# A change to a kernel

A Trainium2 kernel in raw Bass. Each change is traced through the code before it is run; then its result is given, and at the end why.

## The inputs

From the reference program:

~~~python
D_MODEL = 1024
BATCH = 1
SEQ = 256
DEPTH = 2
CHUNK = 64
N_MIXERS = 2
LRU_WIDTH = D_MODEL
LRU_BLOCKS = 8
LRU_BLOCK = LRU_WIDTH // LRU_BLOCKS
CONV_WIDTH = 4
LRU_C = 8.0
FOX_HEADS = 16
FOX_HEAD_DIM = D_MODEL // FOX_HEADS
Q_BLOCK = 2 * CHUNK
D_FF = 7 * D_MODEL // 2
N_EXPERTS = 8
TOP_K = 2
RMS_EPS = 1e-6
N_LRU = (DEPTH + 1) // 2
N_FOX = DEPTH // 2
N_DENSE = (DEPTH + 1) // 2
N_MOE = DEPTH // 2
kernel_name = "hybrid_rglru_fox_moe_trunk"
_drawn_inputs = setup_inputs
def setup_inputs(seed: int = 0) -> dict:
    key = jax.random.key(seed)
    ks = jax.random.split(key, 24)
    f32 = jnp.float32
    nrm = lambda k, shape, s: jax.random.normal(k, shape, f32) * s
    D = D_MODEL
    u = jax.random.uniform(ks[8], (N_LRU, LRU_WIDTH), f32, minval=0.9, maxval=0.999)
    a0 = u ** (1.0 / LRU_C)
    log_lambda = jnp.log(a0) - jnp.log1p(-a0)
    return {
        "x": nrm(ks[0], (BATCH, SEQ, D), 1.0),
        "norm_mix": 1.0 + nrm(ks[1], (DEPTH, D), 0.01),
        "norm_ffn": 1.0 + nrm(ks[2], (DEPTH, D), 0.01),
        "lru_w_in": nrm(ks[3], (N_LRU, D, 2 * LRU_WIDTH), D ** -0.5),
        "lru_conv_w": nrm(ks[4], (N_LRU, CONV_WIDTH, LRU_WIDTH), CONV_WIDTH ** -0.5),
        "lru_conv_b": nrm(ks[5], (N_LRU, LRU_WIDTH), 0.01),
        "lru_w_a": nrm(ks[6], (N_LRU, LRU_BLOCKS, LRU_BLOCK, LRU_BLOCK), LRU_BLOCK ** -0.5),
        "lru_b_a": nrm(ks[7], (N_LRU, LRU_WIDTH), 0.01),
        "lru_w_x": nrm(ks[9], (N_LRU, LRU_BLOCKS, LRU_BLOCK, LRU_BLOCK), LRU_BLOCK ** -0.5),
        "lru_b_x": nrm(ks[10], (N_LRU, LRU_WIDTH), 0.01),
        "lru_log_lambda": log_lambda,
        "lru_w_out": nrm(ks[11], (N_LRU, LRU_WIDTH, D), LRU_WIDTH ** -0.5),
        "fox_w_in": nrm(ks[12], (N_FOX, D, 4 * D + FOX_HEADS), D ** -0.5),
        "fox_b_f": jax.random.uniform(ks[13], (N_FOX, FOX_HEADS), f32, minval=1.0, maxval=6.0),
        "fox_q_gain": 1.0 + nrm(ks[14], (N_FOX, FOX_HEAD_DIM), 0.01),
        "fox_k_gain": 1.0 + nrm(ks[15], (N_FOX, FOX_HEAD_DIM), 0.01),
        "fox_w_out": nrm(ks[16], (N_FOX, D, D), D ** -0.5),
        "ffn_w_gate": nrm(ks[17], (N_DENSE, D, D_FF), D ** -0.5),
        "ffn_w_up": nrm(ks[18], (N_DENSE, D, D_FF), D ** -0.5),
        "ffn_w_down": nrm(ks[19], (N_DENSE, D_FF, D), D_FF ** -0.5),
        "moe_router": nrm(ks[20], (N_MOE, D, N_EXPERTS), D ** -0.5),
        "moe_w_gate": nrm(ks[21], (N_MOE, N_EXPERTS, D, D_FF), D ** -0.5),
        "moe_w_up": nrm(ks[22], (N_MOE, N_EXPERTS, D, D_FF), D ** -0.5),
        "moe_w_down": nrm(ks[23], (N_MOE, N_EXPERTS, D_FF, D), D_FF ** -0.5),
    }
def setup_inputs(seed=0):
    import zlib
    import numpy as np
    out = dict(_drawn_inputs(seed))
    spreads = {}
    factors = {'lru_b_a': 8.0, 'lru_b_x': 4.031, 'fox_q_gain': 4.012, 'fox_k_gain': 4.042}
    for name, (base, spread) in spreads.items():
        noise = np.random.default_rng([zlib.crc32(name.encode()), seed]).standard_normal(out[name].shape)
        drawn = base * np.exp(spread * noise) if base else spread * noise
        out[name] = __import__('jax').numpy.asarray(drawn.astype(out[name].dtype))
    for name, factor in factors.items():
        out[name] = (out[name] * factor).astype(out[name].dtype)
    return out
~~~

## The kernel

This version passes the check below. Parts that the changes do not touch are left out, as marked.

~~~python
from contextlib import ExitStack
import concourse.bass as bass
from concourse import mybir
P = 128
D = 1024
KT = D // P
T = 256
TT = T // P
F = 3584
CW = 512
UK = 4
FC = F // CW
H = 16
HD = D // H
# ... lines 15 to 20 left out
HR = 4
LR = 3
RR = 6
FFN_UNITS = FC * 6
# ... lines 25 to 28 left out
N_MOE = N_FOXOUT + 4
# ... lines 30 to 42 left out
PAIR_W = [2 * CW, 2 * CW, 2 * CW, CW]
PAIR_U = [w // CW * 2 for w in PAIR_W]
def group_table(jobs):
    units, place = [], {}
    def stage(kind, p, steps):
        width = D if kind == "D" else PAIR_W[p]
        tiles = UK * CW // width
# ... lines 50 to 68 left out
class Group:
    def __init__(self, kinds, first, groups, i=None):
        self.kinds, self.jobs, self.i, self.m0, self.g0 = kinds, len(kinds), i, first, groups
        self.table, self.place = TABLES[kinds]
    def units(self, n):
        return at(self.m0 + n, 2 * FFN_UNITS, self.i)
    def nth(self, n, per=1):
        return at(per * self.g0 + n, per, self.i)
    def light(self, n, per=1):
# ... lines 78 to 84 left out
FIRST_H = Group("H", N_MOE, 0)
# ... lines 86 to 90 left out
    return EARLY.index(m) if group in (None, FIRST_H) and m in EARLY else None
# ... lines 92 to 96 left out
def hybrid_trunk(nc, x, norm_mix, norm_ffn, lru_w_in, lru_conv_w, lru_conv_b, lru_w_a, lru_b_a, lru_w_x, lru_b_x,
                 lru_log_lambda, lru_w_out, fox_w_in, fox_b_f, fox_q_gain, fox_k_gain, fox_w_out, ffn_w_gate,
                 ffn_w_up, ffn_w_down, moe_router, moe_w_gate, moe_w_up, moe_w_down, out):
    with ExitStack() as ctx:
        def sem(name):
            return ctx.enter_context(nc.semaphore(name))
        def sb(name, shape, dt=F32, where=None):
            return (where or ctx).enter_context(nc.sbuf_tensor(name, shape, dt))
        ps = ctx.enter_context(nc.psum_tensor("ps", [P, 8, CW], F32))
        raw = sb("raw", [P, RR, UK * CW])
        whi = sb("whi", [P, HR, UK * CW], F32R)
        wlo = sb("wlo", [P, LR, UK * CW], F32R)
# ... lines 109 to 111 left out
        with ExitStack() as l3:
            yl_hi, yl_lo = (sb(s, [P, D], F32R, where=l3) for s in ("yl_hi", "yl_lo"))
            xl = sb("xl", [P, KT, P], F32R, where=l3)
# ... lines 115 to 169 left out
        with ExitStack() as a3:
            oT_hi = sb("oT_hi", [P, KT, T], F32R, where=a3)
            oT_lo = sb("oT_lo", [P, KT, T], F32R, where=a3)
            qT = sb("qT", [P, KT, T], where=a3)
            kT = sb("kT", [P, KT, T], where=a3)
            sg = [sb(s, [P, TT, CW], where=a3) for s in ("sg_a", "sg_b")]
# ... lines 176 to 189 stand in the diff
            with ExitStack() as l4:
                gl = sb("gl", [P, 2 * CW], where=l4)
            gl_r = sb("gl_r", [P, 2 * CW], F32R, where=a4)
            S = sb("S", [P, TT, 2 * P], F32R, where=a4)
            ST = sb("ST", [P, 2, T], F32R, where=a4)
            tk = sb("tk", [P, 12, TT, E], where=a4)
            with ExitStack() as e4:
                early_b = sb("early_b", [P, UK * CW], where=e4)
            aTl = sb("aTl", [P, 2, 2 * UK, P], F32R, where=a4)
# ... lines 199 to 203 left out
            ranked = sb("ranked", [P, 6, E], where=a4)
            tab = sb("tab", [P, 5, NC], where=a4)
            cols = sb("cols", [P, 2 * TT, 2], where=a4)
            weight = sb("weight", [P, 2], where=a4)
        probs = [rows3[:, i * 12 * P:(i + 1) * 12 * P].rearrange("p (a k) -> p a k", k=P) for i in range(2)]
        qf = xpad[:, :, 0:T]
        early = [rows3[:, 0:UK * CW], early_b[:]]
        hTf_hi, hTf_lo = (h[:].rearrange("p k t -> p (k t)") for h in (hT_hi, hT_lo))
        xg_hi, xg_lo = (h[:, 0:D].rearrange("p (k s) -> p k s", s=P) for h in (hTf_hi, hTf_lo))
# ... lines 213 to 218 stand in the diff
        LEFT, RIGHT = range(UK), range(UK, KT)
        T_BANK = {"H": (2, 2), "HL": (0, 4)}
        landed = [sem(f"landed{i}") for i in range(RR)]
        hi_done = sem("hi_done")
        lo_done = sem("lo_done")
        used = sem("used")
        x_in, par_in, wax_in, small_in, gb_in = (sem(s) for s in ("x_in", "par_in", "wax_in", "small_in", "gb_in"))
        consts, pow_done, gx_done = sem("consts"), sem("pow_done"), sem("gx_done")
        par_T, xn_T, gate_r, gate_i, f_mm, f_cum, f_T, qk_T, scored, probs_T, pv_done, o_T, routed, slotted = (
            sem(s) for s in ("par_T", "xn_T", "gate_r", "gate_i", "f_mm", "f_cum", "f_T", "qk_T", "scored",
                             "probs_T", "pv_done", "o_T", "routed", "slotted"))
# ... lines 230 to 247 stand in the diff
        m_ylo, m_acc, m_act, m_tlo, m_S, m_xl, m_col, m_fin = (
            sem(s) for s in ("m_ylo", "m_acc", "m_act", "m_tlo", "m_S", "m_xl", "m_col", "m_fin"))
        l_gcopy, l_gsum, l_silu, l_ucopy, l_usum, l_act, l_T, l_thi, l_tlo = (
            sem(s) for s in ("l_gcopy", "l_gsum", "l_silu", "l_ucopy", "l_usum", "l_act", "l_T", "l_thi", "l_tlo"))
        out_done, sumsq_v, par_in2, ff_T = sem("out_done"), sem("sumsq_v"), sem("par_in2"), sem("ff_T")
        left_done = sem("left_done")
        h_f_done, xn_act = sem("h_f_done"), sem("xn_act")
        early_in = [sem(f"early_in{i}") for i in range(len(EARLY))]
# ... lines 256 to 291 left out
        def _(sp):
# ... lines 293 to 296 left out
            for n, (w, rows, col) in enumerate(front_units()):
                if n == RR:
                    sp.wait_ge(used, 1)
                elif n > RR:
                    sp.wait_ge(lo_done, n - RR)
# ... lines 302 to 306 left out
            def expert_load(group, i, experts):
                job, matrix, row, col, width = group.table[i]
                tiles = UK * CW // width
# ... lines 310 to 313 left out
                if n is not None:
                    sp.dma_start(early[n].rearrange("p (k n) -> p k n", k=tiles), src).then_inc(early_in[n], 16)
                else:
                    pos, before = raw_place(m, group)
                    sp.wait_ge(lo_done, group.units(before - group.m0))
# ... lines 319 to 333 left out
            sp.wait_ge(blocks, 1)
# ... lines 335 to 399 left out
        def _(act):
# ... lines 401 to 486 left out
            for ch in range(2):
                act.wait_ge(used, 2 * ch + 6)
# ... lines 489 to 497 left out
            nc.scalar.activation(wf2[:, :, 0:H], wf[:], ACT.Copy).then_inc(small_hi, 1)
            nc.scalar.activation(rw2[:, :, 0:E], rw[:], ACT.Copy).then_inc(small_hi, 1)
# ... lines 500 to 507 left out
            for c in range(FC):
                hi_to(N_FFN + base(c) + (4 if c else 5))
                act.wait_ge(used, N_FFN + base(c) + (2 if c else 3))
                if c:
                    act.wait_ge(ff_T, c)
                for t in range(TT):
                    nc.scalar.activation(sil[:, t], ps[:, t], ACT.Silu, scale=rstd[:, 2 + t:3 + t]).then_inc(f_silu, 1)
                hi_to(N_FFN + base(c) + 7)
                act.wait_ge(ff_T, c + 1)
                nc.scalar.activation(fT_hi[:, c % 2].rearrange("p c t -> p (c t)"),
                                     ps[:, 2:4].rearrange("p b n -> p (b n)"), ACT.Copy).then_inc(f_ahi, 1)
# ... lines 519 to 524 left out
            for cc in range(5):
# ... lines 526 to 528 left out
                act.wait_ge(used, m + 1)
                both = ps[:, bank:bank + 2].rearrange("p b n -> p (b n)")
                if cc < 4:
# ... lines 532 to 535 left out
                    nc.scalar.activation(junk[:], both, ACT.Square).then_inc(squared, 1)
                if cc == 1:
                    act.wait_ge(f_neg, 1)
                    nc.scalar.activation(fx[:, 2], fx[:, 1], ACT.Exp).then_inc(f_exp, 1)
                if 1 <= cc <= 4:
# ... lines 541 to 543 left out
                    act.wait_ge(qkg_done, 1)
                    nc.scalar.activation(dst.rearrange("p c t -> p (c t)"),
                                         ps[:, 2 * q:2 * q + 2].rearrange("p b n -> p (b n)"), ACT.Copy,
                                         scale=qkg[:, q // 2:q // 2 + 1]).then_inc(qk_done, 1)
                if cc == 4:
                    for t in range(TT):
                        nc.scalar.activation(V[:, t, 0:CW], ps[:, bank + t], ACT.Copy,
                                             scale=rstd[:, 4 + t:5 + t]).then_inc(v_done, 1)
                if cc == 2:
                    act.wait_ge(f_T, 1)
                    nc.scalar.activation(nFT[0:H, :], ps[0:H, 0, 0:T], ACT.Copy).then_inc(fT_hi_done, 1)
            def exps_first(i):
                a = 3 * (1 - i % 2)
                act.wait_ge(nmax, 2 * i + 1)
                for j in range(4):
                    nc.scalar.activation(probs[i % 2][:, j], ps[:, a, j * P:(j + 1) * P], ACT.Exp,
                                         bias=nm[:, i, j:j + 1], accum_out=sm[:, i, j:j + 1]).then_inc(exped, 1)
            def exps_second(i):
                a = 3 * (1 - i % 2)
                act.wait_ge(nmax, 2 * i + 2)
                for j in range(4):
                    nc.scalar.activation(probs[i % 2][:, 4 + 2 * j:6 + 2 * j].rearrange("p a k -> p (a k)"),
                                         ps[:, a + 1 + j // 2, (j % 2) * T:(j % 2 + 1) * T], ACT.Exp,
                                         bias=nm[:, i, 4 + j:5 + j], accum_out=sm[:, i, 4 + j:5 + j]
                                         ).then_inc(exped, 1)
            def probs_hi(*rounds):
                for r in rounds:
# ... lines 571 to 573 left out
                    nc.scalar.activation(pT[:, r % 2].rearrange("p a k -> p (a k)"),
                                         ps[:, 3 * (1 - r // 3 % 2) + r % 3], ACT.Copy).then_inc(pT_done, 1)
            def late_values_hi():
                act.wait_ge(used, N_FOX + 14)
                for t in range(TT):
                    nc.scalar.activation(V[:, t, CW:D], ps[:, 6 + t], ACT.Copy, scale=rstd[:, 4 + t:5 + t]
                                         ).then_inc(v_done, 1)
            def gate_sigmoid(half):
                act.wait_ge(used, N_FOX + 12 + 4 * half)
                for t in range(TT):
                    nc.scalar.activation(sg[half][:, t], ps[:, 6 + t], ACT.Sigmoid, scale=rstd[:, 4 + t:5 + t]
                                         ).then_inc(g_sig, 1)
            def outputs_T_hi(*rounds):
                for r in rounds:
                    act.wait_ge(o_T, r + 1)
                    nc.scalar.activation(oT_hi[:, 2 * r:2 * r + 2].rearrange("p k t -> p (k t)"), ps[:, O_BANKS[r]],
                                         ACT.Copy).then_inc(o_hi, 1)
# ... lines 591 to 619 left out
            hi_to(N_FOXOUT + 3)
            outputs_T_hi(2, 3)
            hi_to(N_MOE + 1)
            transposed_hi(3, LEFT)
            stream_squares(3, 0)
# ... lines 625 to 651 stand in the diff
                nc.scalar.activation(y_hi[job], both(2 * job), ACT.Copy, scale=weight[:, job:job + 1]
                                     ).then_inc(m_yhi, 1)
            def silu(group, p):
                act.wait_ge(used, group.units(group.unit("G", 0, p, -1) + 1))
                nc.scalar.activation(gt[:, 0:PAIR_W[p]], both(4, PAIR_W[p]), ACT.Silu).then_inc(m_silu, 1)
            def act_T_hi(group, p):
                bank = T_BANK[group.kinds][p > 0]
                act.wait_ge(m_T, group.nth(p + 1, PAIRS))
                nc.scalar.activation(aT_hi[:, p % 2].rearrange("p a s -> p (a s)")[:, 0:PAIR_W[p]],
                                     both(bank, PAIR_W[p]), ACT.Copy).then_inc(m_thi, 1)
            def light_copy(group, kind, p):
                act.wait_ge(used, group.units(group.unit(kind, 1, p, -1) + 1))
                nc.scalar.activation(gl_lo[:, 0:PAIR_W[p]],
                                     ps[HD:P, 6:8].rearrange("p b n -> p (b n)")[:, 0:PAIR_W[p]], ACT.Copy
                                     ).then_inc(l_gcopy if kind == "G" else l_ucopy, 1)
# ... lines 667 to 677 left out
            def selection_T(group):
                act.wait_ge(m_TS, group.nth(1))
                if group.jobs == 2:
                    act.wait_ge(m_scat[1], group.nth(0))
                else:
                    act.wait_ge(zeros, 3)
                nc.scalar.activation(ST[:, 0:group.jobs].rearrange("p j t -> p (j t)"), ps[:, 0, 0:group.jobs * T],
                                     ACT.Copy)
                nc.scalar.activation(weight[:, 0:group.jobs], ps[:, 1, 0:3 * group.jobs:3], ACT.Copy
                                     ).then_inc(m_ST, 1)
            def gathered(group, following):
                gathered_hi(following)
# ... lines 690 to 696 stand in the diff
                if group is SECOND_H:
                    y_to_hi(0, group.units(0), group.nth(0))
                for p in range(PAIRS):
                    hi_to(group.unit("G", 0, p, -1) + 3, group)
# ... lines 701 to 704 left out
                    hi_to((group.unit("D", 0, p - 1, 1) if p else group.unit("G", 0, 1, 1)) + 3, group)
# ... lines 706 to 708 left out
            def pair(group, following):
# ... lines 710 to 740 left out
                        hi_to(unit("D", 1, p - 1, 3) + ahead, group)
                        act_T_hi(group, p)
                hi_to(unit("D", 0, 2, 3) + 3, group)
                if following is None:
# ... lines 745 to 754 stand in the diff
            loops = act.value_load(nblk_i[0:1, 0:1], min_val=LOOPS, max_val=LOOPS_MAX)
            pair(Group("HL", PAIRS_M, 2, 0), Group("HL", PAIRS_M + 2 * FFN_UNITS, 3, 0))
            with act.Fori(1, loops) as n:
                pair(Group("HL", PAIRS_M, 2, n), Group("HL", PAIRS_M + 2 * FFN_UNITS, 3, n))
            last = Group("HL", PAIRS_M, 2, loops)
            pair(last, None)
            y_to_hi(1, last.units(2 * FFN_UNITS - 1), last.nth(1))
            for h in range(2):
                act.wait_ge(*((left_done, 1), (used, last.units(2 * FFN_UNITS)))[h])
# ... lines 764 to 766 left out
        def _(pe):
            mm = nc.tensor.matmul
            def tokens_unit(m, b, src, k0, tiles, dst, first, last, steps=range(UK), between=None):
                pe.wait_ge(lo_done, at(m, FFN_UNITS, b))
                for k in steps:
# ... lines 772 to 778 left out
                    if k == UK - 1:
                        ins.then_inc(used, 1)
            def landed_unit(bank):
# ... lines 782 to 789 left out
                ins.then_inc(used, 1)
            def weights_unit(m, bank, half, columns=range(4)):
                pe.wait_ge(lo_done, m)
                for c in columns:
                    dst = ps[:, bank + c // 2, (c % 2) * T:(c % 2 + 1) * T]
                    for k in range(UK):
                        kk = half * UK + k
                        wh, wl = (w[:, m % n, k * CW + c * P:k * CW + (c + 1) * P] for w, n in ((whi, HR), (wlo, LR)))
                        mm(dst, wh, hT_hi[:, kk], start=half == 0 and k == 0 and c % 2 == 0, stop=False,
                           skip_group_check=True)
                        mm(dst, wh, hT_lo[:, kk], start=False, stop=False, skip_group_check=True)
                        ins = mm(dst, wl, hT_hi[:, kk], start=False, stop=half == 1 and k == UK - 1,
                                 skip_group_check=True)
                if c == 3:
                    ins.then_inc(used, 1)
# ... lines 805 to 830 left out
            def lru_gates(ch):
                for g, (bank0, done, read) in enumerate(((4, gate_r, sig_r), (6, gate_i, sig_i))):
                    for i in range(4):
# ... lines 834 to 838 left out
                        mm(ps[:, bank0 + i // 2, (i % 2) * T:(i % 2 + 1) * T], wax[:, g, c], xc[:, c],
                           start=i % 2 == 0, stop=True, skip_group_check=True).then_inc(done, 1)
# ... lines 841 to 888 left out
            for c in range(1, FC):
                n = N_FFN + base(c)
                pe.wait_ge(f_silu, 2 * c)
# ... lines 892 to 925 left out
            for cc in range(5):
# ... lines 927 to 942 left out
                if cc == 2:
# ... lines 944 to 946 left out
                    mm(ps[:, 7, 64 + H:64 + 2 * H], upper[:], fx[:, 7, 1], start=False, stop=True,
                       skip_group_check=True).then_inc(f_cum, 1)
                if 1 <= cc <= 4:
                    qk_transposes(cc - 1)
            def scores(i, *parts):
                s, p = i // 2, i % 2
                rows = slice(p * HD, (p + 1) * HD)
                for qt in range(TT):
                    for part in range(1 + qt):
# ... lines 956 to 964 left out
                        mm(ps[:, bank].rearrange("p (j k) -> p j k", k=w)[:, :, w - P:w], ident_r[:],
                           mask_r[:, P:T].unsqueeze(1).to_broadcast([P, CW // w, P]), start=False, stop=False,
                           skip_group_check=True)
                        for n, j in enumerate(js):
# ... lines 969 to 971 left out
                            ins = mm(dst, qT[rows, c, qs], kT[rows, c, 0:w], start=False, stop=True,
                                     skip_group_check=True)
                        if part == qt:
                            ins.then_inc(scored, 1)
            def probs_transposes(*rounds):
                for r in rounds:
                    i = r // 3
                    pe.wait_ge(exped, 8 * i + (4, 6, 8)[r % 3])
# ... lines 980 to 983 left out
            def values(*rounds):
                for r in rounds:
                    i = r // 3
                    s, p, qt = i // 2, i % 2, int(r % 3 > 0)
                    pe.wait_ge(pT_done, r + 1)
                    for a in range(4):
# ... lines 990 to 994 left out
                        ins = mm(dst, pT[:, r % 2, a], V[:, kt, vs], start=r % 3 == 0 and a == 0, stop=kt == qt,
                                 skip_group_check=True)
# ... lines 997 to 1002 left out
            def out_unit(n, *steps):
                pe.wait_ge(o_lo, 2 * (n // 2) + 2)
# ... lines 1005 to 1008 left out
            pe.wait_ge(qk_done, 3)
            pe.wait_ge(const_r, 3)
            scores(0, 0, 1)
            pe.wait_ge(qk_done, 4)
# ... lines 1013 to 1015 left out
            pe.wait_ge(v_done, 2)
# ... lines 1017 to 1035 left out
            pe.wait_ge(g_sig, 2)
# ... lines 1037 to 1039 left out
            pe.wait_ge(o_done, 8)
# ... lines 1041 to 1048 left out
            pe.wait_ge(o_done, 16)
# ... lines 1050 to 1056 left out
            pe.wait_ge(v_done, 4)
# ... lines 1058 to 1077 left out
            pe.wait_ge(o_done, 32)
# ... lines 1079 to 1085 left out
            def router(ks):
                for k in ks:
                    pe.wait_ge(h_lo, 24 + k + 1)
                    for t in range(TT):
                        hi, lo = of_hT(k, t)
                        for n, a in enumerate((hi, lo)):
                            ins = mm(ps[:, 7, t * 2 * E:(t + 1) * 2 * E], a, rw2[:, k],
                                     start=t == 0 and k == 0 and n == 0, stop=k == KT - 1 and n == 1,
                                     skip_group_check=True)
# ... lines 1095 to 1103 left out
            pe.wait_ge(picked, 1)
            sel = tk[:, 9]
            mm(ps[:, 7, 32:32 + E], upper[:], sel[:, 0], start=True, stop=True, skip_group_check=True)
            mm(ps[:, 7, 40:40 + E], ones[:], sel[:, 0], start=False, stop=False, skip_group_check=True)
            mm(ps[:, 7, 40:40 + E], upper[:], sel[:, 1], start=False, stop=True, skip_group_check=True)
            mm(ps[:, 7, 64:64 + E], ones[:], sel[:, 0], start=False, stop=False, skip_group_check=True)
# ... lines 1110 to 1124 stand in the diff
                    for job in jobs:
                        for q, y in enumerate((y_hi[job], y_lo[job])):
                            ins = mm(ps[:, 2 * j + t], ST[:, job, t * P:(t + 1) * P], y[:, j * CW:(j + 1) * CW],
                                     start=job == jobs[0] and q == 0, stop=job == jobs[-1] and q == 1)
                ins.then_inc(m_scat[j], 1)
            def selection_transposes(group):
                for job in range(group.jobs):
                    for t in range(TT):
                        mm(ps[:, 0, job * T + t * P:job * T + (t + 1) * P], S[:, t, job * P:(job + 1) * P],
# ... lines 1134 to 1139 left out
            def act_transposes(group, p):
                bank = T_BANK[group.kinds][p > 0]
                pe.wait_ge(m_act, group.nth(p + 1, PAIRS))
# ... lines 1143 to 1152 left out
            def light_sum(group, kind, p):
                copied, summed = (l_gcopy, l_gsum) if kind == "G" else (l_ucopy, l_usum)
                pe.wait_ge(copied, group.light(p + 1, PAIRS))
                for h in range(PAIR_W[p] // CW):
                    ins = mm(ps[:, 6 + h], shift[HD:P], gl_lo[:, h * CW:(h + 1) * CW], start=False, stop=True,
                             skip_group_check=True)
                ins.then_inc(summed, 1)
            def last_unit(group, p, n):
                i = group.unit("D", 0, p, n)
                hs, ls = (group.m0 + i) % HR, (group.m0 + i) % LR
                pe.wait_ge(lo_done, group.units(i))
                for h in range(2):
                    for k in range(UK // 2):
                        hi, lo = aT_hi[:, p % 2, 2 * n + k], aT_lo[:, p % 2, 2 * n + k]
                        cols = slice(k * D + h * CW, k * D + (h + 1) * CW)
                        mm(ps[:, h], hi, whi[:, hs, cols], start=False, stop=False)
# ... lines 1169 to 1174 stand in the diff
                pe.wait_ge(lo_done, group.units(i))
                for k in range(tiles):
                    if middle is not None and k == tiles // 2:
                        light_sum(group, *middle)
                    hi, lo = src(k)
                    for h in range(width // CW):
                        cols = slice(k * width + h * CW, k * width + (h + 1) * CW)
                        mm(ps[:, bank + h], hi, whi[:, hs, cols], start=first and k == 0, stop=False)
                        mm(ps[:, bank + h], hi, wlo[:, ls, cols], start=False, stop=False)
                        ins = mm(ps[:, bank + h], lo, whi[:, hs, cols], start=False, stop=last and k == tiles - 1)
                ins.then_inc(used, 1)
            def light_unit(group, i, src, bank, first, last, middle):
                tiles, width = UK * CW // group.table[i][4], group.table[i][4]
                hs, ls = (group.m0 + i) % HR, (group.m0 + i) % LR
                pe.wait_ge(lo_done, group.units(i))
                for k in range(tiles):
                    if middle is not None and k == tiles // 2:
                        light_sum(group, *middle)
                    for h in range(width // CW):
                        cols = slice(k * width + h * CW, k * width + (h + 1) * CW)
                        mm(ps[:, bank + h], src(k), whi[:, hs, cols], start=first and k == 0, stop=False)
                        ins = mm(ps[:, bank + h], src(k), wlo[:, ls, cols], start=False, stop=last and k == tiles - 1)
                ins.then_inc(used, 1)
            def half_unit(group, kind, job, p, n, middle=None):
                i = group.unit(kind, job, p, n)
                row = group.table[i][2]
                edge = (n == 0, n == PAIR_U[p] - 1)
                if job == 0:
                    bank = 6 if kind == "U" and group.jobs == 1 else 4
                    heavy_unit(group, i, lambda k: (xg_hi[:, row + k], xg_lo[:, row + k]), bank, *edge, middle)
                else:
                    light_unit(group, i, lambda k: xl[:, row + k], 6, *edge, middle)
            def down_unit(group, job, p, n, middle=None):
                i = group.unit("D", job, p, n)
                edge = (p == 0 and n == 0, p == PAIRS - 1 and n == PAIR_U[p] - 1)
                if job == 0:
                    heavy_unit(group, i, lambda k: (aT_hi[:, p % 2, 2 * n + k], aT_lo[:, p % 2, 2 * n + k]), 0, *edge,
                               middle)
# ... lines 1213 to 1225 stand in the diff
                        pe.wait_ge(m_ylo, 1)
                        pe.wait_ge(m_ST, 1)
                        for j in range(2):
                            scatter((0,), j)
                    if p:
                        pe.wait_ge(m_act, group.nth(p, PAIRS))
                    for n in range(PAIR_U[p]):
                        half_unit(group, "U", 0, p, n)
                        if p == 0 and n == 1:
                            if group is SECOND_H:
# ... lines 1236 to 1239 left out
                    if p:
                        pe.wait_ge(m_tlo, group.nth(p, PAIRS))
                        for n in range(PAIR_U[p - 1]):
                            down_unit(group, 0, p - 1, n)
# ... lines 1244 to 1257 stand in the diff
                for p in range(PAIRS):
                    for n in range(PAIR_U[p]):
                        if p and n == 0:
                            pe.wait_ge(*((l_act, group.light(1, PAIRS)) if p == 1 else (l_tlo, group.light(p, PAIRS))))
                        half_unit(group, "G", 1, p, n)
                        if p and n == 0:
                            pe.wait_ge(*((m_act, group.nth(1, PAIRS)) if p == 1 else (m_tlo, group.nth(p, PAIRS))))
                        if p == 1 and n == 0:
                            pe.wait_ge(m_ST, group.nth(1))
# ... lines 1267 to 1271 left out
                    if p == 0:
                        light_sum(group, "G", 0)
                        pe.wait_ge(m_ylo, group.twice(3))
                        pe.wait_ge(m_ST, group.nth(0))
                        scatter((1, 0), 0)
                    else:
# ... lines 1278 to 1280 left out
                        pe.wait_ge(m_tlo, group.nth(p, PAIRS))
# ... lines 1282 to 1284 left out
                    for n in range(PAIR_U[p]):
# ... lines 1286 to 1288 left out
                        if n == 0:
                            pe.wait_ge(m_silu, group.nth(p + 1, PAIRS))
# ... lines 1291 to 1299 left out
                        light_transposes(group, p)
                        down_unit(group, 1, p - 1, 3)
                        act_transposes(group, p)
                        down_unit(group, 0, p - 1, 3)
# ... lines 1304 to 1324 stand in the diff
            loops = pe.value_load(nblk_i[0:1, 0:1], min_val=LOOPS, max_val=LOOPS_MAX)
            pair(Group("HL", PAIRS_M, 2, 0), Group("HL", PAIRS_M + 2 * FFN_UNITS, 3, 0))
            with pe.Fori(1, loops) as n:
                pair(Group("HL", PAIRS_M, 2, n), Group("HL", PAIRS_M + 2 * FFN_UNITS, 3, n))
            last = Group("HL", PAIRS_M, 2, loops)
            pair(last, None)
            pe.wait_ge(m_ST, last.nth(1))
# ... lines 1332 to 1341 left out
        def _(dve):
# ... lines 1343 to 1348 left out
            def lo_to(n, group=None):
                first = 0 if group is None else group.m0
                last = N_MOE + LR - 1 if group is None else first + group.jobs * FFN_UNITS - 1
                while first + nxt[0] <= min(first + n, last):
                    m = first + nxt[0]
                    dve.wait_ge(hi_done, m if group is None else group.units(nxt[0]))
                    n_early = early_at(m, group)
                    src = raw[:, raw_place(m, group)[0] % RR] if n_early is None else early[n_early]
                    if m >= LR:
                        dve.wait_ge(used, m - LR + 1 if group is None else group.units(nxt[0] - LR + 1))
                    nc.vector.tensor_tensor(wlo[:, m % LR], src, whi[:, m % HR].bitcast(F32),
                                            ALU.subtract).then_inc(lo_done, 1)
                    nxt[0] += 1
# ... lines 1362 to 1401 left out
            nc.vector.memset(xpad[:, :, 0:CONV - 1], 0.0).then_inc(edges, 1)
# ... lines 1403 to 1422 left out
            dve.wait_ge(edges, 1)
# ... lines 1424 to 1528 left out
            for cc in range(5):
# ... lines 1530 to 1532 left out
                if cc < 4:
                    dve.wait_ge(squared, cc + 1)
# ... lines 1535 to 1542 left out
                if cc == 1:
# ... lines 1544 to 1554 left out
                    dve.wait_ge(f_exp, 1)
# ... lines 1556 to 1572 left out
                if cc == 2:
                    dve.wait_ge(fT_hi_done, 1)
                    nc.vector.tensor_tensor(nFT[32:32 + H, :], ps[0:H, 0, 0:T], nFT[0:H, :].bitcast(F32),
                                            ALU.subtract).then_inc(fT_lo_done, 1)
# ... lines 1577 to 1587 left out
            def outputs(i):
                s, p = i // 2, i % 2
                dve.wait_ge(exped, 8 * i + 8)
                link(nc.vector.reciprocal(rinv[:, i], sm[:, i]))
                dve.wait_ge(pv_done, 3 * i + 3)
                dve.wait_ge(g_sig, 2 * s + 2)
                for qt in range(TT):
                    for j in range(4):
# ... lines 1596 to 1598 left out
                        nc.vector.scalar_tensor_tensor(out=g, in0=ps[:, 3 * (1 - i % 2), r * HD:(r + 1) * HD],
                                                       scalar=rinv[:, i, r:r + 1], in1=g, op0=ALU.mult,
                                                       op1=ALU.mult).then_inc(o_done, 1)
            def outputs_T_lo(*rounds):
                for r in rounds:
                    dve.wait_ge(o_hi, r + 1)
                    nc.vector.tensor_tensor(oT_lo[:, 2 * r:2 * r + 2].rearrange("p k t -> p (k t)"), ps[:, O_BANKS[r]],
                                            oT_hi[:, 2 * r:2 * r + 2].rearrange("p k t -> p (k t)").bitcast(F32),
                                            ALU.subtract).then_inc(o_lo, 1)
# ... lines 1608 to 1627 left out
            for j in range(2):
                lo_to(N_MOE + j)
                dve.wait_ge(used, N_FOXOUT + j + 3)
# ... lines 1631 to 1661 left out
            nc.vector.tensor_scalar(tk[:, 9], tk[:, 2], 1.5, None, ALU.is_lt).then_inc(picked, 1)
# ... lines 1663 to 1666 left out
            for t in range(TT):
                nc.vector.scalar_tensor_tensor(out=hn[:, t], in0=X[:, t], scalar=rstd[:, 6 + t:7 + t], in1=gb[:],
                                               op0=ALU.mult, op1=ALU.mult).then_inc(hn_done, 1)
            dve.wait_ge(slotted, 1)
            link(nc.vector.tensor_tensor(vals[:, 0:2], ps[:, 7, 32:48].rearrange("p (t e) -> p t e", e=E), tk[:, 9],
                                         ALU.mult))
            for t in range(TT):
                ins = nc.vector.tensor_scalar(S[:, t, 0:P], iota[:], vals[:, t, 0:1], None, ALU.is_equal)
            ins.then_inc(m_S, 1)
            nc.vector.tensor_copy(vals[:, 5], ps[:, 7, 64:64 + E])
# ... lines 1677 to 1686 stand in the diff
            link(nc.vector.tensor_reduce(tv[:, 1], tk[:, 4], AX_X, ALU.max))
# ... lines 1688 to 1693 stand in the diff
            link(nc.vector.tensor_tensor(tv[:, 6], tv[:, 3], tv[:, 5], ALU.mult))
            link(nc.vector.tensor_tensor(tk[:, 7], tk[:, 3], bc(tv[:, 5]), ALU.mult))
            link(nc.vector.tensor_tensor(tk[:, 8], tk[:, 6], bc(tv[:, 6]), ALU.mult))
            nc.vector.tensor_tensor(vals[:, 2:4], tk[:, 7], tk[:, 8], ALU.add)
            link(nc.vector.memset(srt[:, 0, 0:1], BIG))
            nc.vector.tensor_copy(cols[:, TT:2 * TT, 0:1], vals[:, 2:4, 0:1])
            nc.vector.memset(cols[:, TT:2 * TT, 1:2], 0.0).then_inc(m_col, 1)
# ... lines 1701 to 1710 left out
            def expert_lists():
                dve.wait_ge(zeros, 1)
# ... lines 1713 to 1725 left out
                nc.vector.tensor_copy(nblk_i[:], cnt[:, 0:1]).then_inc(blocks, 1)
            def one_hot(col, group, jobs):
                dve.wait_ge(m_TS, group.nth(1))
                nc.vector.tensor_copy(cols[:], tab[:, 0:2 * TT, col]).then_inc(m_col, 1)
                dve.wait_ge(m_col, group.nth(2))
# ... lines 1731 to 1735 left out
            def both(bank, n=2 * CW):
                return ps[:, bank:bank + 2].rearrange("p b n -> p (b n)")[:, 0:n]
# ... lines 1738 to 1742 left out
            def accumulate(j, group):
                dve.wait_ge(m_scat[j], group.nth(0))
                xj = X[:, :, j * CW:(j + 1) * CW]
                nc.vector.tensor_tensor(xj, ps[:, 2 * j:2 * j + 2], xj, ALU.add).then_inc(m_acc, 1)
            def product(group, p):
                n, bank = PAIR_W[p], 6 if group.jobs == 1 else 4
                dve.wait_ge(used, group.units(group.unit("U", 0, p, -1) + 1))
                dve.wait_ge(m_silu, group.nth(p + 1, PAIRS))
                nc.vector.tensor_tensor(gt[:, 0:n], gt[:, 0:n], both(bank, n), ALU.mult).then_inc(m_act, 1)
            def act_T_lo(group, p):
                n, bank = PAIR_W[p], T_BANK[group.kinds][p > 0]
                dve.wait_ge(m_thi, group.nth(p + 1, PAIRS))
                nc.vector.tensor_tensor(aT_lo[:, p % 2].rearrange("p a s -> p (a s)")[:, 0:n], both(bank, n),
                                        aT_hi[:, p % 2].rearrange("p a s -> p (a s)")[:, 0:n].bitcast(F32),
                                        ALU.subtract).then_inc(m_tlo, 1)
            def light_product(group, p):
# ... lines 1759 to 1761 left out
                nc.vector.tensor_tensor(gl[0:HD, 0:n], gl[0:HD, 0:n],
                                        ps[0:HD, 6:8].rearrange("p b n -> p (b n)")[:, 0:n], ALU.mult
                                        ).then_inc(l_act, 1)
            def light_T_lo(group, p):
                n = PAIR_W[p] // P
                dve.wait_ge(l_thi, group.light(p + 1, PAIRS))
                nc.vector.tensor_tensor(aTl[:, p % 2, 0:n, HD:P],
# ... lines 1769 to 1774 stand in the diff
            def single(group, following, converted):
                unit = group.unit
                nxt[0] = converted
                lo_to(2, group)
                if group is SECOND_H:
                    y_to_lo(0, 1)
                for p in range(PAIRS):
                    if p == 0 and group is FIRST_H:
# ... lines 1783 to 1836 left out
            dve.wait_ge(blocks, 1)
# ... lines 1838 to 1850 left out
            for j in range(2):
                for t in range(TT):
                    dve.wait_ge(m_scat[j], last.nth(1 + t))
# ... lines 1854 to 1876 left out
~~~

## The check

Each version is built for the chip and then run in the instruction-level simulator with its race detector on. The run must end, and the outputs must be finite and agree with the reference within bounds. A version can fail by a data race, a semaphore race, a deadlock, NaN or inf, wrong values, a read of memory that it has not written, or a refusal by the build. The simulator fills memory that was never written with NaN and refuses most reads of bytes that still belong to an earlier tile. The race detector takes semaphore waits and drains, with what follows from them, as order. Queue order serves between TensorE's matmuls and transposes, except in the row-tile case below; on another engine it does not order a compute instruction's write after an earlier compute instruction's read, whatever the distance. It also counts as data races, when nothing orders them, two engines on one PSUM bank and 32-partition quadrant, reads included; two matmuls from different row tiles of one tiling mode into one bank and quadrant; and two Pool instructions in which different Q7 cores both read or both write the same 16 partitions, the cores being counted from each operand's start partition. A wait on an engine's compute instruction covers its earlier compute instructions. Most reads of SBUF or PSUM bytes last written under another tensor's name are refused, padding included.

## Change 1, to the kernel above

~~~diff
--- before.py
+++ after.py
@@ -176,14 +176,9 @@
             V = sb("V", [P, TT, D], where=a3)
             pT = sb("pT", [P, 2, 4, P], where=a3)
         with ExitStack() as a4:
-            with ExitStack() as h4:
-                hn = sb("hn", [P, TT, D], where=h4)
-            with ExitStack() as t4:
-                aT_hi = sb("aT_hi", [P, 2, 2 * UK, P], F32R, where=t4)
-                aT_lo = sb("aT_lo", [P, 2, 2 * UK, P], F32R, where=t4)
-            sb("aT_home", [P, 4 * D], where=a4)
-            hn_hi = sb("hn_hi", [P, TT, D], F32R, where=a4)
-            hn_lo = sb("hn_lo", [P, TT, D], F32R, where=a4)
+            aT_hi = sb("aT_hi", [P, 2, 2 * UK, P], F32R, where=a4)
+            aT_lo = sb("aT_lo", [P, 2, 2 * UK, P], F32R, where=a4)
+            hn = sb("hn", [P, TT, D], where=a4)
             with ExitStack() as g4:
                 gb = sb("gb", [P, D], where=g4)
             gt = sb("gt", [P, 2 * CW], where=a4)
@@ -213,6 +208,8 @@
         y_hi = (hTf_hi[:, D:2 * D], yl_hi[:])
         y_lo = (hTf_lo[:, D:2 * D], yl_lo[:])
         gl_lo = gl_r[HD:P]
+        def pair_view():
+            return ps[:, 4:8].rearrange("p b n -> p (b n)").rearrange("p (k c) -> p k c", c=2 * P)
         O_BANKS = (4, 5, 6, 7)
         X_BANKS = (1, 4)
         T_BANK0 = (0, 4, 0, 0)
@@ -230,18 +227,18 @@
         sumsq, h_hi, lam_exp, small_hi, xp_in, gelu, sig_r, sig_i, a_exp, th_done, mult_done, z_hi = (
             sem(s) for s in ("sumsq", "h_hi", "lam_exp", "small_hi", "xp_in", "gelu", "sig_r", "sig_i", "a_exp",
                              "th_done", "mult_done", "z_hi"))
-        f_silu, f_ahi, squared, f_exp, fT_hi_done, qk_done, v_done, g_sig, exped, pT_done, o_hi, w_exp, hn_hi_done = (
+        f_silu, f_ahi, squared, f_exp, fT_hi_done, qk_done, v_done, g_sig, exped, pT_done, o_hi, w_exp = (
             sem(s) for s in ("f_silu", "f_ahi", "squared", "f_exp", "fT_hi_done", "qk_done", "v_done", "g_sig",
-                             "exped", "pT_done", "o_hi", "w_exp", "hn_hi_done"))
+                             "exped", "pT_done", "o_hi", "w_exp"))
         chain, par_done, ms_done, xn_done, h_lo, conv_done, lam_neg, lam_done, small_lo, m2_done, z_done, z_lo = (
             sem(s) for s in ("chain", "par_done", "ms_done", "xn_done", "h_lo", "conv_done", "lam_neg", "lam_done",
                              "small_lo", "m2_done", "z_done", "z_lo"))
         x_done, f_act, f_alo, f_neg, f_log, f_negF, fT_lo_done, ssq_done, qn_done, nmax = (
             sem(s) for s in ("x_done", "f_act", "f_alo", "f_neg", "f_log", "f_negF", "fT_lo_done", "ssq_done",
                              "qn_done", "nmax"))
-        o_done, o_lo, hn_done, hn_lo_done, picked, w_diff, blocks, zeros, edges, qkg_done, const_r = (
-            sem(s) for s in ("o_done", "o_lo", "hn_done", "hn_lo_done", "picked", "w_diff", "blocks",
-                             "zeros", "edges", "qkg_done", "const_r"))
+        o_done, o_lo, hn_done, picked, w_diff, blocks, zeros, edges, qkg_done, const_r = (
+            sem(s) for s in ("o_done", "o_lo", "hn_done", "picked", "w_diff", "blocks", "zeros", "edges", "qkg_done",
+                             "const_r"))
         m_T, m_TS, m_gat = (sem(s) for s in ("m_T", "m_TS", "m_gat"))
         m_scat = [sem(f"m_scat{j}") for j in range(2)]
         m_yhi, m_silu, m_thi, m_ST, m_xh = (sem(s) for s in ("m_yhi", "m_silu", "m_thi", "m_ST", "m_xh"))
@@ -625,27 +622,15 @@
             transposed_hi(3, RIGHT)
             stream_squares(3, 1)
             hi_to(N_MOE + 2)
-            for t in range(TT):
-                act.wait_ge(hn_done, t + 1)
-                nc.scalar.activation(hn_hi[:, t], hn[:, t], ACT.Copy).then_inc(hn_hi_done, 1)
             def both(bank, n=2 * CW):
                 return ps[:, bank:bank + 2].rearrange("p b n -> p (b n)")[:, 0:n]
-            def pair_view():
-                return ps[:, 4:8].rearrange("p b n -> p (b n)").rearrange("p (k c) -> p k c", c=2 * P)
             def gathered_hi(group):
-                act.wait_ge(m_gat, group.nth(1, 2))
+                act.wait_ge(m_gat, group.nth(1))
                 if group.jobs == 1:
-                    nc.scalar.activation(xg_hi[:].rearrange("p k s -> p (k s)"), both(4), ACT.Copy).then_inc(m_xh, 1)
+                    nc.scalar.activation(xg_hi[:].rearrange("p k s -> p (k s)"), both(6), ACT.Copy).then_inc(m_xh, 1)
                 else:
                     nc.scalar.activation(xg_hi[:], pair_view()[:, :, 0:P], ACT.Copy)
                     nc.scalar.activation(xl[:, :, 0:HD], pair_view()[:, :, P:P + HD], ACT.Copy).then_inc(m_xh, 1)
-            def gathered_lo(group):
-                act.wait_ge(m_gat, group.nth(2, 2))
-                if group.jobs == 1:
-                    nc.scalar.activation(xg_lo[:].rearrange("p k s -> p (k s)"), both(6), ACT.Copy).then_inc(m_xl, 1)
-                else:
-                    nc.scalar.activation(xg_lo[:], pair_view()[:, :, 0:P], ACT.Copy)
-                    nc.scalar.activation(xl[:, :, HD:P], pair_view()[:, :, P:P + HD], ACT.Copy).then_inc(m_xl, 1)
             def y_to_hi(job, done, weighed):
                 act.wait_ge(used, done)
                 act.wait_ge(m_ST, weighed)
@@ -690,7 +675,6 @@
                 hi_to(group.jobs * FFN_UNITS - 1, group)
                 nxt[0] = 0
                 hi_to(1, following)
-                gathered_lo(following)
             def single(group, following, converted):
                 nxt[0] = converted
                 hi_to(2, group)
@@ -745,10 +729,9 @@
                     hi_to(2 * FFN_UNITS - 1, group)
                 else:
                     gathered(group, following)
-            gathered_hi(FIRST_H)
-            gathered_lo(FIRST_H)
             act.wait_ge(w_diff, 1)
             nc.scalar.activation(tv[:, 3], tv[:, 2], ACT.Exp).then_inc(w_exp, 1)
+            gathered_hi(FIRST_H)
             single(FIRST_H, SECOND_H, LR)
             single(SECOND_H, Group("HL", PAIRS_M, 2), 2)
             act.wait_ge(blocks, 1)
@@ -1110,15 +1093,15 @@
             mm(ps[:, 7, 64:64 + E], ones[:], sel[:, 1], start=False, stop=True,
                skip_group_check=True).then_inc(slotted, 1)
             keep_busy(9)
-            def gather(group, part):
+            def gather(group):
                 pe.wait_ge(m_S, group.nth(1))
-                h, wide = (hn_hi, hn_lo)[part], group.jobs * P
+                wide = group.jobs * P
                 per = CW // wide
                 for k in range(KT):
-                    bank = 4 + k // per + (2 * part if group.jobs == 1 else 0)
                     for t in range(TT):
-                        ins = mm(ps[:, bank, k % per * wide:(k % per + 1) * wide], h[:, t, k * P:(k + 1) * P],
-                                 S[:, t, 0:wide], start=k % per == 0 and t == 0, stop=t == 1, skip_group_check=True)
+                        ins = mm(ps[:, 8 - 2 * group.jobs + k // per, k % per * wide:(k % per + 1) * wide], hn[:, t, k * P:(k + 1) * P],
+                                 S[:, t, 0:wide].bitcast(F32), start=k % per == 0 and t == 0, stop=t == 1,
+                                 skip_group_check=True)
                 ins.then_inc(m_gat, 1)
             def scatter(jobs, j):
                 for t in range(TT):
@@ -1169,6 +1152,22 @@
                         mm(ps[:, h], hi, wlo[:, ls, cols], start=False, stop=False)
                         ins = mm(ps[:, h], lo, whi[:, hs, cols], start=False, stop=k == UK // 2 - 1)
                     ins.then_inc((left_done, used)[h], 1)
+            def opening_unit(group):
+                tiles, width = UK * CW // PAIR_W[0], PAIR_W[0]
+                hs, ls = group.m0 % HR, group.m0 % LR
+                pe.wait_ge(lo_done, group.units(0))
+                pe.wait_ge(m_xh, group.nth(1))
+                for k in range(tiles):
+                    for h in range(width // CW):
+                        cols = slice(k * width + h * CW, k * width + (h + 1) * CW)
+                        mm(ps[:, 4 + h], xg_hi[:, k], whi[:, hs, cols], start=k == 0, stop=False)
+                        mm(ps[:, 4 + h], xg_hi[:, k], wlo[:, ls, cols], start=False, stop=False)
+                pe.wait_ge(m_xl, group.nth(1))
+                for k in range(tiles):
+                    for h in range(width // CW):
+                        cols = slice(k * width + h * CW, k * width + (h + 1) * CW)
+                        ins = mm(ps[:, 4 + h], xg_lo[:, k], whi[:, hs, cols], start=False, stop=False)
+                ins.then_inc(used, 1)
             def heavy_unit(group, i, src, bank, first, last, middle):
                 tiles, width = UK * CW // group.table[i][4], group.table[i][4]
                 hs, ls = (group.m0 + i) % HR, (group.m0 + i) % LR
@@ -1213,13 +1212,17 @@
                 else:
                     light_unit(group, i, lambda k: aTl[:, p % 2, 2 * n + k], 2, *edge, middle)
             def single(group, following):
-                pe.wait_ge(m_xh, group.nth(1))
-                pe.wait_ge(m_xl, group.nth(1))
+                if group is not FIRST_H:
+                    pe.wait_ge(m_xh, group.nth(1))
+                    pe.wait_ge(m_xl, group.nth(1))
                 for p in range(PAIRS):
                     if p:
                         pe.wait_ge(m_silu, group.nth(p, PAIRS))
                     for n in range(PAIR_U[p]):
-                        half_unit(group, "G", 0, p, n)
+                        if group is FIRST_H and p == 0 and n == 0:
+                            opening_unit(group)
+                        else:
+                            half_unit(group, "G", 0, p, n)
                         if p == 1 and n == 1:
                             act_transposes(group, 0)
                     if p == 0 and group is SECOND_H:
@@ -1244,14 +1247,10 @@
                             if n == 1:
                                 act_transposes(group, p)
                             if p == PAIRS - 1 and n == 2:
-                                gather(following, 0)
+                                gather(following)
                 pe.wait_ge(m_tlo, group.nth(PAIRS, PAIRS))
                 for n in range(PAIR_U[PAIRS - 1]):
                     down_unit(group, 0, PAIRS - 1, n)
-                    if n == 0:
-                        if following.jobs == 2:
-                            pe.wait_ge(m_xh, following.nth(1))
-                        gather(following, 1)
             def pair(group, following):
                 pe.wait_ge(m_xh, group.nth(1))
                 pe.wait_ge(m_xl, group.nth(1))
@@ -1304,21 +1303,16 @@
                 pe.wait_ge(l_tlo, group.light(PAIRS, PAIRS))
                 pe.wait_ge(m_tlo, group.nth(PAIRS, PAIRS))
                 if following is not None:
-                    gather(following, 0)
+                    gather(following)
                 down_unit(group, 1, PAIRS - 1, 0)
                 down_unit(group, 0, PAIRS - 1, 0)
-                if following is not None:
-                    pe.wait_ge(m_xh, following.nth(1))
-                    gather(following, 1)
                 down_unit(group, 1, PAIRS - 1, 1)
                 if following is not None:
                     down_unit(group, 0, PAIRS - 1, 1)
                 else:
                     last_unit(group, PAIRS - 1, 1)
-            pe.wait_ge(hn_hi_done, 2)
-            gather(FIRST_H, 0)
-            pe.wait_ge(hn_lo_done, 2)
-            gather(FIRST_H, 1)
+            pe.wait_ge(hn_done, 2)
+            gather(FIRST_H)
             single(FIRST_H, SECOND_H)
             single(SECOND_H, Group("HL", PAIRS_M, 2))
             pe.wait_ge(blocks, 1)
@@ -1677,10 +1671,6 @@
             nc.vector.tensor_scalar(vals[:, 4], iota[:, 0:E], -1.0, None, ALU.add)
             nc.vector.scalar_tensor_tensor(out=srt[:, 0], in0=ps[:, 7, 64:64 + E], scalar=float(E), in1=rank[:, 0],
                                            op0=ALU.mult, op1=ALU.add)
-            for t in range(TT):
-                dve.wait_ge(hn_hi_done, t + 1)
-                nc.vector.tensor_tensor(hn_lo[:, t], hn[:, t], hn_hi[:, t].bitcast(F32), ALU.subtract
-                                        ).then_inc(hn_lo_done, 1)
             link(nc.vector.scalar_tensor_tensor(out=tk[:, 4], in0=tk[:, 3], scalar=-BIG, in1=logits, op0=ALU.mult,
                                                 op1=ALU.add))
             nc.vector.tensor_reduce(tv[:, 0], logits, AX_X, ALU.max)
@@ -1688,6 +1678,18 @@
             link(nc.vector.tensor_tensor(tv[:, 2], tv[:, 1], tv[:, 0], ALU.subtract))
             nc.vector.tensor_tensor(tv[:, 2], tv[:, 2], rstd[:, 6:8], ALU.mult).then_inc(w_diff, 1)
             lo_to(N_MOE + 2)
+            def gathered_lo(group):
+                dve.wait_ge(m_xh, group.nth(1))
+                if group.jobs == 1:
+                    nc.vector.tensor_tensor(xg_lo[:].rearrange("p k s -> p (k s)"),
+                                            ps[:, 6:8].rearrange("p b n -> p (b n)"),
+                                            xg_hi[:].rearrange("p k s -> p (k s)").bitcast(F32), ALU.subtract
+                                            ).then_inc(m_xl, 1)
+                else:
+                    nc.vector.tensor_tensor(xg_lo[:], pair_view()[:, :, 0:P], xg_hi[:].bitcast(F32), ALU.subtract)
+                    nc.vector.tensor_tensor(xl[:, :, HD:P], pair_view()[:, :, P:P + HD],
+                                            xl[:, :, 0:HD].bitcast(F32), ALU.subtract).then_inc(m_xl, 1)
+            gathered_lo(FIRST_H)
             dve.wait_ge(w_exp, 1)
             link(nc.vector.tensor_scalar(tv[:, 4], tv[:, 3], 1.0, None, ALU.add))
             link(nc.vector.reciprocal(tv[:, 5], tv[:, 4]))
@@ -1769,6 +1771,8 @@
                                         both(6 if p else 2).rearrange("p (a s) -> p a s", s=P)[:, 0:n, 0:HD],
                                         aTl[:, p % 2, 0:n, 0:HD].bitcast(F32), ALU.subtract).then_inc(l_tlo, 1)
             def finished(group, following):
+                lo_to(group.jobs * FFN_UNITS - 2, group)
+                gathered_lo(following)
                 lo_to(group.jobs * FFN_UNITS - 1, group)
                 nxt[0] = 0
                 lo_to(1, following)
~~~

### Trace

1. Hunks in the diff's order.
- SBUF in `a4`: `aT_hi`, `aT_lo` and `hn` become three permanent 8 KiB tensors. `hn_hi`, `hn_lo` and the `aT_home` reserve go, so every later `a4` tensor moves down 8 KiB.
- `pair_view` moves to common scope.
- Semaphores `hn_hi_done` and `hn_lo_done` go.
- ACT: the `hn_hi` copies and `gathered_lo` go. `gathered_hi` waits `m_gat` at `nth(1)` and reads banks 6,7 for one job. In `gathered`, the `gathered_lo` call goes. At the start, `gathered_hi(FIRST_H)` follows the Exp.
- PE: `gather` is one pass over fp32 `hn` and `S.bitcast(F32)`, with bank `8 - 2*jobs + k//per`. `opening_unit` is new. The part-1 gathers and their waits go. The first gather waits `hn_done` 2.
- DVE: the `hn_lo` subtractions go. `gathered_lo` computes PSUM minus `xg_hi` and increments `m_xl`. `finished` calls it.

2. SBUF layout in KiB from the `a4` base. Old: `hn`/`aT_hi` 0-8, `aT_lo` 8-16, `hn_hi` 16-24, `hn_lo` 24-32, `gb`/`gt` 32-36, `gl` 36-40, `S` 40-42, `ST` 42-44. New: `aT_hi` 0-8, `aT_lo` 8-16, `hn` 16-24, `gb`/`gt` 24-28, `gl` 28-32, `S` 32-34, `ST` 34-36, `tk` 36-36.75, `early_b`/`aTl` 36.75-44.75. The total shrinks, so space does not fail. With `a3` at the same base, `qT` is 16-24, `kT` 24-32, `sg_a`/`sg_b` 32-40, `V` 40-48 and `pT` 48-52. `hn` over `qT` is written after the output projection; the scores precede that through softmax, values, `o_done` and `o_T`, so this closes.

3. Do the moved DMA targets meet live attention data? `gb` now covers 24-28, the first four chunks of `kT`; formerly it covered `sg_a`. `early_b` now covers most of `sg_b` and `V[:,0]`; formerly it covered the end of `V` and `pT`. The DVE writes `sg_b` in `outputs(3)` after `pv_done`, and PE reads it after `o_done` 32. Whether the early load waits that long depends on lines left out around the load. This stays undecided and carries no weight.

4. Operands of the new gather. The stationary operand is `hn[:, t, k*P:(k+1)*P]`, 128 columns of fp32. The moving operand is `S[:, t, 0:wide].bitcast(F32)`, 128 or 256 columns, also fp32. Both are in SBUF with output in PSUM, at most one bank per matmul. `hn` is written by two DVE instructions counted in `hn_done`; `wait_ge(hn_done, 2)` covers them, and `m_S` covers `S`. No operand fault shows.

5. Banks of the first gather. `FIRST_H` has jobs = 1, so wide = 128, per = 4 and bank = `8 - 2 + k//4`. Trips k = 0..3 write bank 6 at columns 0, 128, 256, 384. Trips k = 4..7 write bank 7 at the same columns. At k = 4, t = 0, `start=True` writes `ps[:, 7, 0:128]`.

6. Who else uses bank 7 at that time? PE put the rank counts there: `ps[:, 7, 32:32+E]`, `ps[:, 7, 40:40+E]` and `ps[:, 7, 64:64+E]`, then incremented `slotted`. The DVE readers in order are:
- `tensor_tensor(vals[:, 0:2], ps[:, 7, 32:48]...)` after `slotted`;
- the `S` builds, the last with `ins.then_inc(m_S, 1)`;
- `tensor_copy(vals[:, 5], ps[:, 7, 64:64 + E])`;
- `scalar_tensor_tensor(out=srt[:, 0], in0=ps[:, 7, 64:64 + E], ...)`.
The last two come after the `m_S` increment.

7. Does a wait keep PE's k = 4 matmul behind those reads? PE executes `pe.wait_ge(hn_done, 2)` and then `pe.wait_ge(m_S, group.nth(1))`, with `nth(1)` = 0 + 1 = 1. `hn_done` 2 precedes the `S` builds. `m_S` 1 is raised by the second `S` build, before the `vals[:, 5]` copy. A wait on a compute instruction covers the engine's earlier compute instructions, not its later ones. Nothing within `gather` waits again between k = 3 and k = 4. For `FIRST_H`, PE awaits `m_xh` and `m_xl` only in `opening_unit`, after the gather.

8. How was this ordered before? Part 0 for one job wrote banks 4,5. Part 1 wrote banks 6,7 only after `wait_ge(hn_lo_done, 2)`. The `hn_lo` subtractions stood after the `srt` read in DVE order, so that wait covered both bank 7 reads. The removed wait was the ordering edge.

9. Could the eight bank 6 matmuls supply enough delay? Delay is not order for the race detector. The columns also overlap: k = 4 writes 0:128 and the DVE reads 64:72. Even disjoint columns would conflict, since the Trainium skill's PSUM page says that two engines on one bank and quadrant at once collide, reads included. The pair `vals[:, 5]` copy / k = 4 matmul is therefore unordered on every schedule. If PE won, the list counts in `vals[:, 5]` and `srt` would also be damaged.

10. The remaining gathers. In `single` the gather follows `act_transposes(group, p)` at p = 3, which waits `m_act` for that pair; `product` had read bank 6 (bank 7 last at p = 2) and waited `m_silu` for bank 4. So banks 6,7 for `SECOND_H`, or 4..7 for a following pair, are free there. In `pair` the gather follows the waits on `l_tlo` and `m_tlo` for the last pair, after the light and heavy products. These close.

11. The conversions. ACT reads the banks after `m_gat` and writes `xg_hi`; the DVE waits `m_xh` and then reads the same banks and `xg_hi`, so the ACT and DVE reads do not meet. For pairs, `m_xh` is on the second ACT copy and covers the first. `xg_lo` and `xl` are rewritten after `m_gat`, which follows PE's last half unit in program order. PE's next reads wait `m_xh` and `m_xl`.

12. `opening_unit`: with width 1024 there are tiles k = 0,1 and banks 4,5. `start=k == 0` occurs once per bank, the hi products run after `m_xh`, and the lo products after `m_xl`. `used` rises once, as in `heavy_unit`. `rows` 0 and 1 match the unit's first rows. ACT's Exp waits `w_diff`, which precedes `gathered_lo(FIRST_H)` on DVE, and `gathered_hi` needs only `m_gat`. No cycle shows.

13. Weighing: the shift of `early_b` is possible trouble on unseen waits. The bank 7 conflict rests wholly on printed lines, is met at the first gather and holds on any schedule. Forecast: a data race between PE's gather into bank 7 and the DVE reads of `ps[:, 7, 64:72]`.

Verdict before the run: it fails with a data race (chance of passing: 4 in 100).

### Result

The version failed with a data race.

~~~text
PsumBankConflict: PSUM bank conflict (core 0): PE WRITE(ps) and the earlier DVE READ(ps) both use PSUM bank 7, partitions 0-31, and nothing orders them: the earlier instruction is DVE instruction #335 and engine PE is only synchronized with DVE instructions through #332.
Prior Instruction I-12601 : DVE TensorScalarPtr out=[dt.float32@srt_set:[[16, 128], [1, 8]]] in=[dt.float32@ps_set+3648:[[4096, 128], [1, 8]], 8, dt.float32@tk_set+16:[[192, 128], [1, 8]]] op0=AluOpType.mult reverse0=False op1=AluOpType.add reverse1=False apply_transpose=False is_tensor_scalar_addr=False is_scalar_tensor_tensor=True is_tensor_tensor_scan=False negate_second_output=False 
Current Instruction I-7008 :  PE Matmult out=[dt.float32@ps_set+3584:[[4096, 128], [1, 128]]] in=[dt.float32@S_set:[[512, 128], [1, 128]], dt.float32@hn_set+512:[[2048, 128], [1, 128]]] start_tensor_calc=True stop_tensor_calc=False tile_size=(128, 128) tile_position=(0, 0) 
~~~

## Trying a fix

Steps 6 and 7 found this. PE is synchronized through DVE #332, the second `S` build that raises `m_S`; DVE #335 is the `srt` read of bank 7. Raising `m_S` on `srt` instead covers both late reads with the wait already in `gather`.

~~~diff
--- before.py
+++ after.py
@@ -1666,10 +1666,9 @@
                                          ALU.mult))
             for t in range(TT):
-                ins = nc.vector.tensor_scalar(S[:, t, 0:P], iota[:], vals[:, t, 0:1], None, ALU.is_equal)
-            ins.then_inc(m_S, 1)
+                nc.vector.tensor_scalar(S[:, t, 0:P], iota[:], vals[:, t, 0:1], None, ALU.is_equal)
             nc.vector.tensor_copy(vals[:, 5], ps[:, 7, 64:64 + E])
             nc.vector.tensor_scalar(vals[:, 4], iota[:, 0:E], -1.0, None, ALU.add)
             nc.vector.scalar_tensor_tensor(out=srt[:, 0], in0=ps[:, 7, 64:64 + E], scalar=float(E), in1=rank[:, 0],
-                                           op0=ALU.mult, op1=ALU.add)
+                                           op0=ALU.mult, op1=ALU.add).then_inc(m_S, 1)
             link(nc.vector.scalar_tensor_tensor(out=tk[:, 4], in0=tk[:, 3], scalar=-BIG, in1=logits, op0=ALU.mult,
                                                 op1=ALU.add))
~~~

PE's wait for `m_S` 1 now covers both `S` builds, the `vals[:, 5]` copy and `srt`, so bank 7 is free at k = 4. The count stays one, and no wait stands between the old and new place, so no cycle arises. The old version let the `logits` reads run beside writes to bank 7, so they are likely elsewhere. What remains is a fault hidden behind this one: the moved `early_b`, or the later conversions. Chance of passing: 85 in 100.

The patched version passed the check.

The run confirms that `m_S` on the `srt` read orders both bank 7 reads before the gather, in the simulator; the patched version was not run on a chip. It cures the fault and keeps the single-pass gather. It gives up the overlap of the bank 6 matmuls with three DVE instructions, of which `vals[:, 4]` reads no PSUM. A separate semaphore on `srt`, awaited before k = 4, would keep it. The definition of `logits` is left out, but the pass bears out that it lies elsewhere: its printed reads come after `srt` on the DVE, and no wait printed in `gather` orders them before the bank 7 matmuls.

## Why change 1 failed

The deciding rule is in the Trainium skill's PSUM page: two engines on one bank and quadrant need an order, reads included. A wait on a DVE compute instruction's increment covers that instruction and earlier compute ones, not those behind it. Before the change, the `hn_lo_done` wait stood between the reads and bank 7.

On a chip an overlap raises `PSUM_COLLISION` and spoils the read, and a late read would take gathered data as counts. Whether the timings meet was not run.

The trace in hindsight. The deciding steps 5, 7 and 8 hold. Step 6 has the order and the two late reads right, but it wrongly lists the `S` builds among the readers of bank 7: they read `iota` and `vals`. Step 9 named the `vals[:, 5]` copy and step 13 both reads of 64:72; the message reports the `srt` one.

Step 3 rested on left-out waits around the loads of `gb` and `early_b`, as it said. The patched version keeps that layout, so the doubt is settled for the simulator. Its overlap list is short by 0.75 KiB, since `early_b` ends at 44.75 and enters `V[:, 1]`. Step 12's `rows` match rests on the left-out table. The later gathers and `opening_unit` also passed in the simulator, though no run tested them alone.

To carry over. When a change drops a wait or moves a write to another PSUM bank, list every earlier read and write of that bank and quadrant by the other engines. Check that a remaining wait covers the last one on each engine, including those issued after the increment that the writer waits on.
